# A change to a kernel

A Trainium2 kernel in raw Bass. Each change is traced through the code before it is run; then its result is given, and at the end why.

## The inputs

From the reference program:

~~~python
D_MODEL = 1024
BATCH = 1
SEQ = 256
DEPTH = 1
N_HEADS = 8
HEAD_DIM = 64
ATTN_WIDTH = N_HEADS * HEAD_DIM
IDX_HEADS = 8
IDX_DIM = 64
TOPK_MAX = 256
Q_BLOCK = 128
CONV_CH = 512
CONV_WIDTH = 31
D_FF = -(-8 * D_MODEL // (3 * 256)) * 256
N_MOD = 6
EPS = 1e-6
CHUNK = 64
N_MEM = 256
ROPE_THETA = 10000.0
NEG = -1e30
A_HEADS = 4
A_DK = 64
A_DV = 2 * A_DK
A_QK_W = A_HEADS * 2 * A_DK
A_WIDTH = A_HEADS * A_DV
B_HEADS = 8
B_DH = 64
B_WIDTH = B_HEADS * B_DH
B_LEFT_CHUNKS = 8
B_MAX_REL = 256
X_HEADS = 4
X_DH = D_MODEL // X_HEADS
D_FF_2 = -(-(8 * D_MODEL) // (3 * 256)) * 256
OFF_QA = 0
OFF_KA = OFF_QA + A_QK_W
OFF_VA = OFF_KA + A_QK_W
OFF_QB = OFF_VA + A_WIDTH
OFF_KB = OFF_QB + B_WIDTH
OFF_VB = OFF_KB + B_WIDTH
OFF_GA = OFF_VB + B_WIDTH
OFF_GB = OFF_GA + D_MODEL
IN_COLS = OFF_GB + D_MODEL
_drawn_inputs = setup_inputs
def setup_inputs(seed=0):
    out = dict(first_inputs(seed))
    for name, value in second_inputs(seed + 1).items():
        if name != "x":
            out[name + "_2"] = value
    return out
def setup_inputs(seed=0):
    import zlib
    import numpy as np
    out = dict(_drawn_inputs(seed))
    spreads = {}
    factors = {'norm_mix_g': 4.509,
     'b_dw': 6.16,
     'conv_ln_g': 8.0,
     'conv_ln_b': 8.0,
     'norm_ffn_g': 7.095,
     'lam_q1_2': 8.0,
     'lam_k1_2': 3.133,
     'rel_bias_2': 7.682,
     'norm_cross_g_2': 8.0,
     'norm_mem_g_2': 7.19,
     'lam_q2_2': 3.784,
     'lam_k2_2': 2.764,
     'norm_ffn_g_2': 8.0}
    for name, (base, spread) in spreads.items():
        noise = np.random.default_rng([zlib.crc32(name.encode()), seed]).standard_normal(out[name].shape)
        drawn = base * np.exp(spread * noise) if base else spread * noise
        out[name] = __import__('jax').numpy.asarray(drawn.astype(out[name].dtype))
    for name, factor in factors.items():
        out[name] = (out[name] * factor).astype(out[name].dtype)
    return out
~~~

## The kernel

This version passes the check below. Parts that the changes do not touch are left out, as marked.

~~~python
from contextlib import ExitStack
import concourse.bass as bass
from concourse import mybir
from concourse.alu_op_type import AluOpType as ALU
F32 = mybir.dt.float32
F32R = mybir.dt.float32r
ACT = mybir.ActivationFunctionType
AX_X = mybir.AxisListType.X
P = 128
SEQ = 256
TT = SEQ // P
D = 1024
KD = D // P
W = 512
# ... lines 15 to 27 left out
PIECE = 1024
RAW = 4
RING = 4
IN1 = 5192
IN2 = 5120
C_Q, C_K, C_V, C_QI, C_KI, C_WI, C_U, C_GA, C_GB = 0, 512, 1024, 1536, 2048, 2112, 2120, 3144, 4168
# ... lines 34 to 36 left out
IN1_COLS = (C_U, C_U + W, C_QI, C_Q, C_K, C_V, C_GA, C_GA + W, C_GB, C_GB + W)
IN2_COLS = (E_QB, E_KB, E_QA, E_KA, E_VB)
def constants(np):
# ... lines 40 to 43 left out
    parts["half"] = np.full((P, KD), -0.5)
# ... lines 45 to 52 left out
    cos, sin = np.cos(ang).astype(np.float32), np.sin(ang).astype(np.float32)
    parts["cos"] = np.concatenate([cos, cos], 1).reshape(TT, P, 64).transpose(1, 0, 2).reshape(P, TT * 64)
    parts["sin"] = np.concatenate([-sin, sin], 1).reshape(TT, P, 64).transpose(1, 0, 2).reshape(P, TT * 64)
    at, n = {}, 0
    for name, a in parts.items():
# ... lines 58 to 64 stand in the diff
P_PA, U_PA = 41, 11
P_PC, U_PC = 45, 13
P_OUT1, U_OUT1 = 49, 15
P_FI1, U_FI1 = 57, 17
# ... lines 69 to 81 left out
def block_of(p):
    return (p // 2, p % 2) if p <= P_SMALL else (1 + (p - 1) // 2, (p - 1) % 2)
def pair_blocks(b):
    pairs = [q for p in (P_FI1, P_FI2) for q in range(block_of(p)[0], block_of(p)[0] + 2 * NSLAB_FF + 2)]
# ... lines 86 to 97 stand in the diff
    0, 8, 16, 24, 32, 40, 48, 52, 56, 60, 61
V_ROWS = V_ADA + 48
FILL = (2,) + (1,) * 14 + (0,)
ADA_AT = (0, 1, 2, 7, 8, 9, 10, 11)
MIXED = (("h", E_VA), ("k", W), ("h", E_GA), ("h", E_GA + W), ("h", E_GB), ("h", E_GB + W), ("v", 0))
# ... lines 103 to 106 left out
LOOP_PIECES = sum(FILL2)
AHEAD_PIECES = 4 + sum(AHEAD2)
A1_TAPS = (1,) + (9,) * 10 + (7,)
LATE_TILES = {11: 1, 12: 1, 13: 1, 14: 1, 15: 3}
def filled(n, fill=FILL):
    return sum(fill[:max(n, 0)])
def build(nc, a, out):
# ... lines 114 to 117 left out
    def region(nbytes):
        at = cursor[0]
        cursor[0] += (nbytes + 31) // 32 * 32
        return at
    def sb(name, shape, dtype=F32, at=None):
        n = 4
        for s in shape[1:]:
            n *= s
# ... lines 126 to 132 stand in the diff
    z_at = region(2 * KF * SEQ * 4)
    z = sb("z_projected", [P, TT, IN1], at=z_at)
    xs_z = sb("scaled_rows_early", [P, TT, D], at=z_at)
    ada_start = [sb(f"ada_start{n}", [P, BLK], at=z_at + 8192 * (n + 1)) for n in range(4)]
    f_hi = sb("ff_hi", [P, KF, SEQ], F32R, at=z_at)
    f_lo = sb("ff_lo", [P, KF, SEQ], F32R, at=z_at + KF * SEQ * 4)
    f_at = region(KD * SEQ * 4)
    f_h1 = sb("feature_rows_early", [P, KD, SEQ], at=f_at)
    mem_hi = sb("mem_hi", [P, KD, SEQ], F32R, at=f_at)
    m_at = region(KD * SEQ * 4)
    mem_lo = sb("mem_lo", [P, KD, SEQ], F32R, at=m_at)
    ada_start += [sb("ada_start4", [P, BLK], at=m_at), sb("ada_start5", [P, BLK], at=f_at)]
    g_at = region(2 * D * 4)
# ... lines 146 to 151 left out
    def C(name, lo=0, hi=None):
        c0, c1 = cols[name]
        return const[:, c0 + lo:(c1 if hi is None else c0 + hi)]
# ... lines 155 to 166 left out
    u_at = region(24576)
# ... lines 168 to 188 left out
    w_at = region(14 * 1024)
# ... lines 190 to 205 left out
    k_rows = mem_v = z[:, :, E_QB:E_QB + D]
    merged = z[:, :, 0:D]
    bank = [nc.alloc_psum_tensor(f"bank{i}", [P, W], F32) for i in range(8)]
    def S(name):
        return nc.alloc_semaphore(name)
    raw_landed = [S(f"raw_landed{i}") for i in range(RAW)]
    second_landed = [S(f"second_half_landed{i}") for i in range(RAW)]
    hi_ready, lo_ready, piece_used = S("hi_ready"), S("lo_ready"), S("piece_used")
    acc_free = [S("acc0_free"), S("acc1_free")]
    acc_done = S("acc0_done")
    small_landed = S("small_landed")
    late_landed = S("late_landed")
    final_landed = S("final_landed")
    ada_landed = [S("ada_landed0"), S("ada_landed1")]
    ada_start_landed = [S(f"ada_start_landed{n}") for n in range(8)]
    ada_step = S("ada_step")
    nt = {k: S("norm_" + k) for k in ("sumsq", "mean", "rstd", "rows0", "rows1", "turned", "feat_act",
                                      "feat_dve", "hi", "lo")}
    out_done = S("out_done")
    class Named:
        def __init__(self):
            self.made = {}
        def __getitem__(self, name):
            if name not in self.made:
                self.made[name] = S(name)
            return self.made[name]
    sem = Named()
    FAMILIES = [("attention", ("a1_", "b_", "d_", "x_"),
                 {n: (16, 16, 8, 8) for n in ("scores", "turned", "pT", "pv")}
                 | {"negmax": (0, 0, 0, 8), "max": (16, 16, 16, 8), "exp": (16, 16, 16, 8), "bias": (16, 8, 0, 0), "recip": (1, 1, 16, 2)}),
                ("projection", ("m1_", "m2_", "m3_"),
                 {n: (4, 4, 4) for n in ("merged", "merged_turned", "hi", "lo")}),
# ... lines 238 to 248 left out
    def after(tag, name, value):
        _, tags, counts = family(tag)
        base = sum(counts[name][:tags.index(tag)]) if name in counts else 0
# ... lines 252 to 260 left out
    w2 = {n: a[n].rearrange("o k n -> (o k) n") for n in (
        "w_in", "w_attn_proj", "w_conv_proj", "w_out", "w_ffn_in", "w_ffn_out", "w_ada",
# ... lines 263 to 275 left out
    def ada_count(slab):
        return 8 * slab - sum(pe_tiles(n) for n in range(min(2 * slab, 8)))
# ... lines 278 to 285 left out
    def _(sp):
        sp.dma_start(c_cols[:], a["c"].rearrange("o (k p) -> p (o k)", p=P), allow_slow_non_contiguous=True).then_inc(sem["c_landed"], 16)
        early = cols["half"][1]
        sp.dma_start(const[:, 0:early], const_dram[:, 0:early]).then_inc(sem["const_landed"], 16)
# ... lines 290 to 293 left out
        for name, r, n in rows:
            sp.dma_start(vec_rows[r:r + n, :], a[name].rearrange("o (k p) -> (o k) p", p=P)).then_inc(small_landed, 16)
        sp.dma_start(tap_rows[:], a["w_dw"].rearrange("o t i c -> (o t i) c")).then_inc(small_landed, 16)
        sp.wait_ge(*ada_signal(1))
        sp.dma_start(x[:], a["x"].rearrange("o (t p) d -> p (o t) d", p=P)).then_inc(sem["x_landed"], 16)
# ... lines 299 to 308 stand in the diff
            elif wide == "pair":
                dst = dst.rearrange("p (k h n) -> p k h n", k=4, h=2)
                sp.dma_start(dst[:, :, 1, :], src[1]).then_inc(second_landed[b % RAW], 16)
                dst, src = dst[:, :, 0, :], src[0]
            elif wide == "long":
                dst = dst.rearrange("p (k n) -> p k n", k=2)
                if pair_blocks(b):
                    sp.dma_start(dst[:, 1, :], src[:, 1, :]).then_inc(second_landed[b % RAW], 16)
# ... lines 317 to 319 left out
            sp.dma_start(dst, src).then_inc(raw_landed[b % RAW], 16)
        for j in range(2):
            sp.wait_ge(*ada_signal(6 + j))
            load(j, slab_src(w2["w_in"], 4 * j, IN1_COLS[0]))
        load(2, w2["w_in"].rearrange("(k p) n -> p k n", p=P)[:, :, C_KI:C_U], "small")
        load(3, slab_src(w2["w_in"], 0, IN1_COLS[1]))
        sp.dma_start(const[:, early:], const_dram[:, early:]).then_inc(sem["shapes_landed"], 16)
        load(4, slab_src(w2["w_in"], 4, IN1_COLS[1]))
        for s, c in enumerate(IN1_COLS[2:]):
            for j in range(2):
                load(5 + 2 * s + j, slab_src(w2["w_in"], 4 * j, c))
        sp.dma_start(final_g[:], a["norm_final_g"].partition_broadcast(P)).then_inc(final_landed, 16)
        for n, name in enumerate(("lam_q1_2", "lam_k1_2", "lam_q2_2", "lam_k2_2")):
            sp.dma_start(lam[:, n, :], a[name].rearrange("o d -> (o d)").partition_broadcast(P)).then_inc(late_landed, 16)
        b = 21
        for c in range(2):
            load(b + c, slab_src(w2["w_attn_proj"], 0, c * W))
        for c in range(2):
            load(b + 2 + c, slab_src(w2["w_conv_proj"], 0, c * W))
        b = 25
        for j in range(4):
            load(b + j, slab_src(w2["w_out"], 4 * (j // 2), (j % 2) * W))
        def load_ff(b, win, wout):
            for j in range(2):
                load(b + j, pair_src(win, 4 * j, 0), "pair")
            with sp.Fori(0, 5) as i:
# ... lines 346 to 351 left out
            with sp.Fori(0, 2) as i:
                for j in range(4):
                    load(b + 3 + j, v[:, bass.ds(i * 8 + (6 + 2 * j), 2), :], "long", i, 8)
        sp.wait_ge(sem["conv_lo"], 2)
        sp.dma_start(mem_rows[:], a["mem_2"].rearrange("o (t p) d -> p (o t) d", p=P)).then_inc(sem["mem_landed"], 16)
        load_ff(29, w2["w_ffn_in"], w2["w_ffn_out"])
        rb = a["rel_bias_2"].rearrange("o h r -> (o h) r")
        sp.wait_ge(sem["mem_turned"], 4)
        sp.wait_ge(sem["mem_sumsq"], TT)
        src = bass.AP(tensor=rb.tensor, offset=rb.offset + 1 + P, ap=[[1, P], [2 * SEQ + 1, HEADS], [1, SEQ]])
        sp.dma_start(rel_rows[:], src).then_inc(sem["rel_landed"], 16)
        for j in range(2):
            load(62 + j, slab_src(w2["w_ckv_2"], 4 * j, 0))
        for s, c in enumerate(IN2_COLS):
            for j in range(2):
                load(64 + 2 * s + j, slab_src(w2["w_in_2"], 4 * j, c))
        for m, (kind, c) in enumerate(MIXED):
            for j in range(2):
                load(74 + 2 * m + j, slab_src(w2["w_in_2" if kind == "h" else "w_ckv_2"], 4 * j, c + D * (kind == "v")))
        for n, name in ((88, "w_up_b_2"), (90, "w_up_a_2")):
            for c in range(2):
                load(n + c, slab_src(w2[name], 0, c * W))
        for j in range(4):
            load(92 + j, slab_src(w2["w_out_2"], 4 * (j // 2), (j % 2) * W))
        sp.wait_ge(sem["final1_done"], TT)
        sp.dma_start(final_g[:], a["norm_final_g_2"].partition_broadcast(P)).then_inc(final_landed, 16)
        for c in range(2):
            load(96 + 3 * c, slab_src(w2["w_ckv_2"], 4 * c, D + W))
            for j in range(2):
                load(97 + 3 * c + j, slab_src(w2["w_cq_2"], 4 * j, c * W))
        for j in range(4):
            load(102 + j, slab_src(w2["w_co_2"], 4 * (j // 2), (j % 2) * W))
        load_ff(106, w2["w_gate_up_2"], w2["w_down_2"])
        for t in range(TT):
            for c in range(2):
                cs = slice(c * W, (c + 1) * W)
                sp.wait_ge(sem["result"], 2 * t + c + 1)
                sp.dma_start(out.rearrange("o (t p) d -> p (o t) d", p=P)[:, t, cs], x[:, t, cs]).then_inc(out_done, 16)
        sp.wait_ge(out_done, 16 * TT * 2)
    @block.gpsimd
    def _(pool):
# ... lines 393 to 395 left out
        def ada_block(n):
            if n == 10:
                pool.wait_ge(ada_step, ada_count(4) + 1)
            elif n == 11:
                pool.wait_ge(ada_step, ada_count(4) + 4)
                pool.wait_ge(sem["vec_turned"], 1)
# ... lines 402 to 409 stand in the diff
            pool.wait_ge(nt["mean"], n + 1)
            pool.tensor_tensor(stat[:, 4:6], stat[:, 2:4], C("half", 0, 2), ALU.pow).then_inc(nt["rstd"], 1)
        for n in range(8):
            ada_block(n)
# ... lines 414 to 417 left out
        pool.wait_ge(raw_landed[0], 16)
        for n in range(8, 10):
            ada_block(n)
        gate_bias(2, g_mix)
        for n in range(10, 12):
            ada_block(n)
        pool.wait_ge(nt["lo"], 4 * F_OF[N_H1] + 4)
        for n in range(12, 14):
# ... lines 426 to 432 stand in the diff
        pool.tensor_tensor(stat[:, 62:64], stat[:, 60:62], C("half", 0, TT), ALU.pow).then_inc(sem["ln_rstd"], 1)
        rstd(N_H2)
        pool.wait_ge(nt["lo"], 4 * F_OF[N_H2] + 4)
        for n in range(20, 24):
            ada_block(n)
        pool.wait_ge(sem["mem_mean"], 1)
        pool.tensor_tensor(stat[:, 52:54], stat[:, 50:52], C("half", 0, TT), ALU.pow).then_inc(sem["mem_rstd"], 1)
# ... lines 440 to 442 left out
        pool.tensor_tensor(stat[:, 24:32], stat[:, 16:24], C("half", 0, 8), ALU.pow).then_inc(sem["sub_rstd"], 1)
        rstd(N_CR)
        rstd(N_F2)
        for t in range(TT):
            pool.wait_ge(sem["final2_mean"], t + 1)
            pool.tensor_tensor(stat[:, 6 + t:7 + t], stat[:, 4 + t:5 + t], C("half", 0, 1), ALU.pow)\
                .then_inc(sem["final2_rstd"], 1)
    @block.tensor
    def _(pe):
        def mm3(ps, kt, t, hi, lo, wh, wl, start, stop):
            ts = slice(t * P, (t + 1) * P)
            pe.matmul(ps, hi[:, kt, ts], wh, start=start, stop=False)
            pe.matmul(ps, hi[:, kt, ts], wl, start=False, stop=False)
# ... lines 456 to 473 stand in the diff
                if j == 0 and freed_by is not None:
                    pe.wait_ge(*freed_by)
                elif j == 0 and u >= 2 and hidden is None:
                    pe.wait_ge(acc_free[t], (u - (pair is None) if free is None else free) + i * 2)
# ... lines 478 to 488 stand in the diff
        def slab(p, u, i=0, norm=None, counted=True):
            for j in range(4):
                piece(p + j, u, j, 4, i, 0, norm, counted=counted)
        def turn(n, src):
            for g in range(4):
# ... lines 494 to 496 left out
                for kk in range(2):
                    kt = 2 * g + kk
                    for t in range(TT):
                        last = pe.transpose(bank[4 + g][:, kk * SEQ + t * P:kk * SEQ + (t + 1) * P],
# ... lines 501 to 513 left out
        def turn4(b0, src_cols, src, done, n=CG):
            for g in range((n + 1) // 2):
                for kk in range(min(2, n - 2 * g)):
                    c = src_cols + (2 * g + kk) * P
                    for t in range(TT):
                        last = pe.transpose(bank[b0 + g][:, kk * SEQ + t * P:kk * SEQ + (t + 1) * P],
# ... lines 520 to 562 left out
        pe.wait_ge(lo_ready, P_SMALL + 1)
        pe.wait_ge(sem["mod_copied"], 1)
        pe.wait_ge(sem["vec_copied"], 2)
        sm_hi = w_hi[:, P_SMALL % RING, 0:KD * SMALL].rearrange("p (k n) -> p k n", k=KD)
        sm_lo = w_lo[:, P_SMALL % RING, 0:KD * SMALL].rearrange("p (k n) -> p k n", k=KD)
        out = bank[2 * (U_SMALL % 2)][0:SMALL, 0:SEQ]
        for kt in range(KD):
# ... lines 570 to 573 left out
        last.then_inc(piece_used, 1)
        def reduce_gate(step, slot, b):
            pe.wait_ge(ada_step, step)
            for c in range(2):
                last = pe.matmul(bank[b + c][:], ones, ada_acc[:, slot + c, :], start=True, stop=True)
# ... lines 579 to 586 left out
        def logits(n0, n1):
            for n in range(n0, n1):
# ... lines 589 to 592 left out
                half = slice(64 * (h % 2), 64 * (h % 2) + 64)
                pe.matmul(bank[4 + n % 2][:, 0:keys], qiT[half, h // 2, t * P:(t + 1) * P], kiT[half, 0:keys],
# ... lines 595 to 598 left out
        for s in range(1, 6):
            for j in range(4):
                piece(P_IN1 + 4 * s + j, U_IN1 + s, j, 4)
# ... lines 602 to 643 left out
        def attention(tag, q, k, v_cols, pv_banks, between, first, beside=lambda n: None):
            def scores(n):
                h, t = STEPS[n]
                keys = P * (t + 1)
                half = slice(64 * (h % 2), 64 * (h % 2) + 64)
                if n >= 3:
                    pe.wait_ge(*after(tag, "max", n - 2))
                pe.matmul(score_bank(n)[:, 0:keys], q[half, h // 2, t * P:(t + 1) * P], k[half, h // 2, 0:keys],
# ... lines 652 to 681 left out
        def gate_pieces(n):
            for j in range(max(filled(n), 2), filled(n + 1)):
                piece(P_IN1 + 24 + j, U_IN1 + 6 + j // 4, j % 4, 4, pair=1)
# ... lines 685 to 700 left out
        def last_modulation(scores):
            scores(0)
            scores(1)
            piece(P_IN1 + 24, U_IN1 + 6, 0, 4, pair=1, free=U_IN1 + 5)
            evicted(5)
            piece(P_IN1 + 25, U_IN1 + 6, 1, 4, pair=1)
# ... lines 707 to 710 left out
        def half_columns(p, u, c, ready, kbase):
            for j in range(2):
                piece(p + 2 * c + j, u + c, j, 2, 0, kbase, None, ready)
        def turn_merged(tag, half):
            pe.wait_ge(*after(tag, "merged", TT * (half + 1)))
            for g in (2 * half, 2 * half + 1):
                for kk in range(2):
                    kt = 2 * g + kk
                    for t in range(TT):
                        last = pe.transpose(bank[4 + g][:, kk * SEQ + t * P:kk * SEQ + (t + 1) * P],
                                            z[:, t, kt * P:(kt + 1) * P], ident)
                last.then_inc(event(tag, "merged_turned"), 1)
        def conv_columns(c):
            for j in range(2):
                piece(P_PC + 2 * c + j, U_PC + c, j, 2, ready=(sem["conv_lo"], j + 1), hi=conv_hi, lo=conv_lo)
# ... lines 726 to 744 left out
        def project(p, u, tag, turned=False, meanwhile=None):
            for c in range(2):
                for j in range(2):
                    piece(p + 2 * c + j, u + c, j, 4, 0, 0, None, after(tag, "lo", j + 1))
                if c == 0:
                    turn_merged(tag, 1)
            for t in range(TT):
                for n in range(4):
# ... lines 753 to 761 stand in the diff
                        kt = 2 * j + kk
                        last = mm3(bank[2 * ((u + c) % 2) + t][:], kt, t, a_hi, a_lo, wh[:, kk, :], wl[:, kk, :],
                                   False, kt == KD - 1)
                    if t:
                        last.then_inc(piece_used, 1)
# ... lines 767 to 780 left out
        def feed_forward(p, u, norm, tag, gate_slot=None, last_one=False):
            def turn_hidden(s, wait, i=0):
                pe.wait_ge(*after(tag, "hidden", wait + i * 4))
                for kk in range(2):
                    for t in range(TT):
                        last = pe.transpose(bank[4 + s % 2][:, kk * SEQ + t * P:kk * SEQ + (t + 1) * P],
                                            ff_hid[:, t, kk * P:(kk + 1) * P], ident)
# ... lines 788 to 791 left out
            with pe.Fori(0, 5) as i:
                for s in (1, 2):
                    for j in range(4):
                        piece(p + 4 * s + j, u + s, j, 4, i, hidden=after(tag, "hidden", TT * (s - 1)), counted=False)
                        if j == 1:
# ... lines 797 to 803 stand in the diff
                    for c in range(2):
                        o = pe.matmul(bank[out_bank(t, c)][:], lhs[:, kt, ts], w[:, c * W:(c + 1) * W],
                                      start=(kt == 0 and n == 0), stop=(kt == KF - 1 and n == 2))
                if then is not None:
                    o.then_inc(then, count)
            split = KF - RING
# ... lines 810 to 816 stand in the diff
                output(kt, 0, piece_used)
            for kt in range(2, split):
                if kt == 5 and not last_one:
                    pe.wait_ge(*after(tag, "hidden_lo", NSLAB_FF))
                    pe.wait_ge(sem["mem_landed"], 16)
                    for g in range(4):
                        for kk in range(2):
                            c = 2 * g + kk
                            for t in range(TT):
                                last = pe.transpose(bank[4 + g][:, kk * SEQ + t * P:kk * SEQ + (t + 1) * P],
                                                    mem_rows[:, t, c * P:(c + 1) * P], ident)
                        last.then_inc(sem["mem_turned"], 1)
                if kt == 2:
                    turn_hidden(NSLAB_FF - 1, TT * NSLAB_FF)
# ... lines 831 to 842 stand in the diff
                else:
                    output(kt, 0)
            for kt in range(split, KF):
                output(kt, 1, piece_used)
        feed_forward(P_FI1, U_FI1, N_H2, "f1_", 4)
        for j in range(4):
            if j == 3:
                turn_x(lambda t, k1: (sem["final1_done"], t + 1))
            piece(P_K0 + j, U_K0, j, 4, hi=mem_hi, lo=mem_lo, freed_by=(acc_free[0], U_K0))
# ... lines 852 to 879 left out
        def mixed_piece(j):
            hi, lo = (a_hi, a_lo) if MIXED[j // 4][0] == "h" else (mem_hi, mem_lo)
            piece(P_IN2 + 20 + j, U_IN2 + 5 + j // 4, j % 4, 4, pair=1, hi=hi, lo=lo,
# ... lines 883 to 898 left out
        def d_scores(n):
            h, t = DS[n]
            keys = P * (t + 1)
            for c in range(2):
# ... lines 903 to 905 left out
                half = slice(64 * c, 64 * c + 64)
                last = pe.matmul(bank[D_BANKS[m % len(D_BANKS)]][:, 0:keys], qaT[half, h, t * P:(t + 1) * P],
                                 kaT[half, h, 0:keys], start=True, stop=True)
# ... lines 909 to 953 left out
        def value_piece(j):
            piece(P_V1 + j + 4 * (j // 2), U_V1, j, 4, hi=mem_hi, lo=mem_lo, pair=0, free=U_OUT2 + 1)
        def turn_q(half, b):
            for g in range(2):
                for kk in range(2):
                    kt = 4 * half + 2 * g + kk
                    for t in range(TT):
                        last = pe.transpose(bank[b + g][:, kk * SEQ + t * P:kk * SEQ + (t + 1) * P],
# ... lines 962 to 975 left out
        def x_scores(n):
# ... lines 977 to 982 left out
            for kk in range(2):
                last = pe.matmul(bank[4 + n % 2][:, 0:SEQ], qxT[:, 2 * h + kk, t * P:(t + 1) * P],
                                 mem_kT[:, 2 * h + kk, :], start=(kk == 0), stop=(kk == 1))
# ... lines 986 to 1017 left out
        x_values(len(DS) - 1)
        project(P_CO, U_CO, "m3_", True)
        feed_forward(P_FI2, U_FI2, N_F2, "f2_", last_one=True)
    @block.scalar
# ... lines 1022 to 1039 stand in the diff
            for t in range(TT):
                if pieces_ahead and t in pieces_ahead:
                    conv(*pieces_ahead[t])
                if done is not None:
                    act.wait_ge(*done(t))
                act.activation(junk[:, t, :], src[:, t, :], ACT.Square, accum_out=stat[:, t:t + 1])\
                    .then_inc(nt["sumsq"], 1)
        def rows1(n, src, dst):
            act.wait_ge(nt["rstd"], n + 1)
            act.wait_ge(nt["sumsq"], TT * (n + 1))
            act.activation(dst[:, 1, :], src[:, 1, :], ACT.Copy, scale=stat[:, 5:6]).then_inc(nt["rows1"], 1)
        def features(n, f, gain, shift, first=None):
            fi = F_OF[n]
            def affine(g):
                act.wait_ge(nt["turned"], 4 * fi + g + 1)
                for kk in range(2):
                    kt = 2 * g + kk
                    last = act.activation(f[:, kt, :], bank[4 + g][:, kk * SEQ:(kk + 1) * SEQ], ACT.Identity,
                                          scale=gain[:, kt:kt + 1], bias=shift[:, kt:kt + 1])
                last.then_inc(nt["feat_act"], 1)
            def rounded(g):
                act.wait_ge(nt["feat_dve" if g % 2 else "feat_act"], 2 * fi + g // 2 + 1)
                act.activation(a_hi[:, 2 * g:2 * g + 2, :], f[:, 2 * g:2 * g + 2, :], ACT.Copy).then_inc(nt["hi"], 1)
# ... lines 1063 to 1069 left out
        def features_x(n, gain):
            fi = F_OF[n]
            for g in range(4):
                act.wait_ge(nt["turned"], 4 * fi + g + 1)
                for kk in range(2):
                    kt = 2 * g + kk
                    last = act.activation(a_hi[:, kt, :], bank[4 + g][:, kk * SEQ:(kk + 1) * SEQ], ACT.Copy,
                                          scale=gain[:, kt:kt + 1])
                last.then_inc(nt["hi"], 1)
        def copy_pair(done, n, dst, b, copied):
            act.wait_ge(done, n)
            act.activation(dst, two(b), ACT.Copy).then_inc(copied, 1)
# ... lines 1082 to 1088 left out
        features(N_H1, f_h1, gain1, modT[:, 0:8], P_FIRST)
        def slab_out(p, u, c, func, i=0, pair=None, scaled=False):
            for t in range(TT):
                if t == 0:
                    act.wait_ge(acc_done, u + 1 + i * 2)
                else:
                    act.wait_ge(piece_used, p + 1 + i * 8)
                act.activation(z[:, t, bass.ds(i * (2 * W) + c, W)] if not isinstance(i, int) else z[:, t, c:c + W],
                               bank[2 * (u % 2 if pair is None else pair) + t][:], func,
                               scale=stat[:, 4 + t:5 + t] if scaled else 1.0).then_inc(acc_free[t], 1)
        def softmax_exp(tag, n):
# ... lines 1100 to 1104 left out
            act.activation(p_work[:, n % 2, 0, 0:keys], s_work[:, n % 2, 0, 0:keys], ACT.Exp, scale=-1.0,
                           bias=stat[:, 32 + n % 2:33 + n % 2], accum_out=stat[:, 36 + t * 8 + h:37 + t * 8 + h])\
                .then_inc(event(tag, "exp"), 1)
        def project_slabs(p, u, n):
            for s in range(n):
# ... lines 1110 to 1124 left out
                act.activation(z[:, 0, IN2_COLS[s]:IN2_COLS[s] + W], bank[2 * ((u + s) % 2)][:], ACT.Copy,
                               scale=stat[:, 4:5]).then_inc(acc_free[0], 1)
        def relu(n0, n1):
            for n in range(n0, n1):
# ... lines 1129 to 1132 left out
                act.activation(relu_t[:, n % 2, 0:keys], bank[4 + n % 2][:, 0:keys], ACT.Relu, scale=DH ** -0.5)\
# ... lines 1134 to 1138 left out
        slab_out(P_FIRST + 3, U_FIRST, IN1_COLS[0], ACT.Copy)
        conv(P_SMALL + 4)
        for t in range(TT):
            act.wait_ge(piece_used, P_SMALL + 1)
            act.activation(kiT[0:SMALL, t * P:(t + 1) * P], bank[2 * (U_SMALL % 2)][0:SMALL, t * P:(t + 1) * P], ACT.Copy)\
                .then_inc(acc_free[t], 1)
        for s in range(1, 6):
            for k in range(4):
                conv(P_IN1 + 4 * s + 4 + k)
# ... lines 1148 to 1170 left out
        def softmax_steps(tag, between, weights, started, beside=lambda n: None):
            for n in range(started, 1):
                softmax_exp(tag, n)
            for n, (h, t) in enumerate(STEPS):
# ... lines 1175 to 1181 left out
                act.activation(pT[:, n % 2, 0:t + 1, :], bank[6][:, 0:P * (t + 1)].rearrange("p (k n) -> p k n", k=t + 1),
                               ACT.Copy).then_inc(event(tag, "pT"), 1)
# ... lines 1184 to 1193 left out
        for g in range(2):
            act.wait_ge(sem["y1_turned"], g + 1)
            act.activation(a_hi[:, 2 * g:2 * g + 2, :], two(6 + g), ACT.Copy).then_inc(sem["y1_hi"], 1)
# ... lines 1197 to 1208 left out
        for g in range(CG):
            last = act.activation(conv_in[:, g, 0:SEQ], conv_out[:, g, :], ACT.Silu,
                                  scale=vt[:, V_CLG + g:V_CLG + g + 1], bias=vt[:, V_CLB + g:V_CLB + g + 1])
# ... lines 1212 to 1218 left out
        def merged_hi(tag, half):
            for g in (2 * half, 2 * half + 1):
                act.wait_ge(*after(tag, "merged_turned", g + 1))
                act.activation(a_hi[:, 2 * g:2 * g + 2, :], two(4 + g), ACT.Copy).then_inc(event(tag, "hi"), 1)
# ... lines 1223 to 1243 left out
        def feed_forward(p, u, tag, following, scaled=False):
            def silu(s, i=0):
                act.wait_ge(piece_used, p + 4 * s + 4 + i * 8)
                for t in range(TT):
                    act.activation(ff_act[:, t, :], bank[2 * ((u + s) % 2) + t][:, 0:GW], ACT.Silu,
                                   scale=stat[:, 4 + t:5 + t] if scaled else 1.0)\
                        .then_inc(event(tag, "silu"), 1)
            def hidden_hi(s, dst, i=0):
                act.wait_ge(*after(tag, "hidden_turned", s + 1 + i * 2))
                act.activation(dst, two(4 + s % 2), ACT.Copy).then_inc(event(tag, "hidden_hi"), 1)
# ... lines 1254 to 1293 left out
        for t in range(TT):
            act.wait_ge(*((piece_used, P_K0 + 4) if t else (acc_done, U_K0 + 1)))
# ... lines 1296 to 1305 left out
        def mixed_slab_out(m):
# ... lines 1307 to 1310 left out
            for t in range(TT):
                if t == 0:
                    act.wait_ge(acc_done, U_IN2 + 5 + m + 1)
                else:
                    act.wait_ge(piece_used, P_IN2 + 20 + 4 * m + 4)
                scale = stat[:, 52 + t:53 + t] if kind in "kv" else stat[:, 4 + t:5 + t]
                act.activation(z[:, t, dst:dst + W], bank[2 + t][:], ACT.Copy, scale=scale).then_inc(acc_free[t], 1)
        def mixed_weights(n):
            conv(P_IN2 + 24 + filled(n, AHEAD2), AHEAD2[n])
        def keys_out(n):
            if n in TURN_AT:
                g = TURN_AT.index(n)
                act.wait_ge(sem["t2"], 7 + g)
                act.activation(kaT[:, g, :], bank[6][:, SEQ:2 * SEQ], ACT.Copy).then_inc(sem["t2_copied_act"], 1)
        softmax_steps("b_", mixed_out, mixed_weights, 2, keys_out)
        def d_exp(n):
# ... lines 1327 to 1330 left out
            for c in range(2):
                k = 2 * (n % 2) + c
                act.activation(p_work[:, n % 2, c, 0:keys], s_work[:, n % 2, c, 0:keys], ACT.Exp, scale=-1.0,
# ... lines 1334 to 1336 left out
        for n in range(8):
# ... lines 1338 to 1346 left out
            act.activation(pT[:, n % 2, 0:n % 2 + 1, :], bank[6][:, 0:keys].rearrange("p (k n) -> p k n", k=n % 2 + 1),
                           ACT.Copy).then_inc(event("d_", "pT"), 1)
        mixed_out(24)
        conv(P_IN2 + 20 + AHEAD_PIECES, LOOP_PIECES + 4 - AHEAD_PIECES)
        for g in range(2):
            act.wait_ge(sem["y2_turned"], 1 + g)
            act.activation(a_hi[:, 2 * g:2 * g + 2, :], two(6 + g), ACT.Copy).then_inc(sem["y2_hi"], 1)
        def gate_sigmoid(c0, half=None):
            for c in (c0, c0 + W) if half is None else (c0 + half * W,):
# ... lines 1356 to 1367 left out
        for g in range(2):
            act.wait_ge(sem["ya_feat"], g + 1)
            act.activation(a_hi[:, 4 + 2 * g:6 + 2 * g, :], f_u[:, 2 * g:2 * g + 2, :], ACT.Copy).then_inc(sem["y2_hi"], 1)
# ... lines 1371 to 1382 left out
        def query_out(c):
            act.wait_ge(acc_done, (U_CQ1 if c else U_CQ) + 1)
            act.activation(qx_rows[:, 0, c * W:(c + 1) * W], bank[2][:], ACT.Copy, scale=stat[:, 4:5])\
# ... lines 1386 to 1391 left out
        act.activation(mem_v[:, 0, W:2 * W], bank[0][:], ACT.Copy, scale=stat[:, 52:53]).then_inc(acc_free[0], 1)
        conv(P_CQ1 + 3)
        def x_exp(n):
# ... lines 1395 to 1398 left out
            act.activation(p_work[:, n % 2, 0, :], bank[4 + n % 2][:, 0:SEQ], ACT.Exp, scale=1.0 / 16,
# ... lines 1400 to 1404 left out
        for n in range(8):
# ... lines 1406 to 1410 left out
            act.activation(pT[:, n % 2, :, :], bank[6 + n % 2][:, 0:SEQ].rearrange("p (k n) -> p k n", k=2), ACT.Copy)\
# ... lines 1412 to 1425 left out
        for t in range(TT):
            for c in range(2):
                act.wait_ge(acc_free[t], U_FI2 + c + 1)
                act.activation(xs_u[:, t, c * W:(c + 1) * W], x[:, t, c * W:(c + 1) * W], ACT.Square, scale=1.0 / 32,
                               accum_out=stat[:, 2 * t + c:2 * t + c + 1]).then_inc(sem["final2_squares"], 1)
    @block.vector
# ... lines 1432 to 1442 stand in the diff
        def two(b):
            return bank[b][:].rearrange("p (k n) -> p k n", k=2)
        def mean(n):
            dve.wait_ge(nt["sumsq"], TT * (n + 1))
            dve.tensor_scalar(stat[:, 2:4], stat[:, 0:2], 1.0 / D, EPS, ALU.mult, ALU.add).then_inc(nt["mean"], 1)
# ... lines 1448 to 1450 left out
        def features(n, f, gain, shift, first=None):
            fi = F_OF[n]
            def affine(g):
                dve.wait_ge(nt["turned"], 4 * fi + g + 1)
                for kk in range(2):
                    kt = 2 * g + kk
                    last = dve.tensor_scalar(f[:, kt, :], bank[4 + g][:, kk * SEQ:(kk + 1) * SEQ], gain[:, kt:kt + 1],
                                             shift[:, kt:kt + 1], ALU.mult, ALU.add)
                last.then_inc(nt["feat_dve"], 1)
            def residue(g):
                dve.wait_ge(nt["hi"], 4 * fi + g + 1)
                ks = slice(2 * g, 2 * g + 2)
                dve.tensor_tensor(a_lo[:, ks, :], f[:, ks, :], a_hi[:, ks, :], ALU.subtract).then_inc(nt["lo"], 1)
# ... lines 1464 to 1475 left out
        def features_x(n, gain, p, pieces, second=None):
            fi = F_OF[n]
            for g in range(4):
                dve.wait_ge(nt["hi"], 4 * fi + g + 1)
                for kk in range(2):
                    kt = 2 * g + kk
                    last = dve.scalar_tensor_tensor(out=a_lo[:, kt, :], in0=bank[4 + g][:, kk * SEQ:(kk + 1) * SEQ],
                                                    scalar=gain[:, kt:kt + 1], in1=a_hi[:, kt, :],
                                                    op0=ALU.mult, op1=ALU.subtract)
                last.then_inc(nt["lo"], 1)
# ... lines 1486 to 1492 left out
        def ada_ops(k0, slab, slot, k1=None):
            for k in range(k0, k0 + 2 if k1 is None else k1):
# ... lines 1495 to 1499 left out
                if k == 0:
                    o = dve.tensor_scalar(slot, w, c, None, ALU.mult)
                else:
                    dve.wait_ge(ada_step, ada_count(slab) + k - (pe_tiles(n - 1) if slab < 4 and k >= 4 else 0))
                    o = dve.scalar_tensor_tensor(out=slot, in0=w, scalar=c, in1=slot, op0=ALU.mult, op1=ALU.add)
# ... lines 1505 to 1520 left out
        dve.tensor_tensor(modT[:, 0:16], bank[2][:, 0:16], vt[:, V_ADA:V_ADA + 16], ALU.add).then_inc(sem["mod_copied"], 1)
        dve.wait_ge(sem["mod_copied"], 1)
        dve.scalar_tensor_tensor(out=gain1[:], in0=modT[:, 8:16], scalar=1.0, in1=vt[:, V_MIX:V_MIX + 8],
                                 op0=ALU.add, op1=ALU.mult).then_inc(sem["gains"], 1)
        dve.wait_ge(sem["gains"], 1)
        features(N_H1, f_h1, gain1, modT[:, 0:8], P_FIRST)
        def rope(i, op):
# ... lines 1528 to 1542 left out
            else:
                dve.wait_ge(sem["rope_cos"], i + 1)
                dve.tensor_tensor(heads, heads, turned, ALU.add).then_inc(sem["rope_sum"], 1)
        def lambda_dots():
            dve.wait_ge(late_landed, 64)
            for c in range(2):
                dve.tensor_tensor_reduce(tmp_rows[:, 0, c * DH:(c + 1) * DH], lam[:, 2 * c, :], lam[:, 2 * c + 1, :],
                                         1.0, 0.0, ALU.mult, ALU.add, stat[:, 54 + c:55 + c]).then_inc(sem["lam_dots"], 1)
        def lambda_sum():
            dve.wait_ge(sem["lam_exp"], 1)
            dve.scalar_tensor_tensor(out=stat[:, 58:59], in0=stat[:, 56:57], scalar=0.8 - 0.6, in1=stat[:, 57:58],
                                     op0=ALU.add, op1=ALU.subtract).then_inc(sem["lambda"], 1)
        def band_step(n):
# ... lines 1556 to 1559 left out
            if t == 0:
                if n >= 2:
                    dve.wait_ge(*after("b_", "max", n - 1))
                dve.scalar_tensor_tensor(out=bias_t[:, h % 2, :], in0=rel_rows[:, h, ::-1], scalar=8.0, in1=C("chunk"),
                                         op0=ALU.mult, op1=ALU.add).then_inc(event("b_", "bias"), 1)
# ... lines 1565 to 1571 left out
        def project_slabs(p, u, n):
            for s in range(n):
# ... lines 1574 to 1590 left out
                dve.wait_ge(piece_used, p + 4 * s + 4)
# ... lines 1592 to 1603 left out
        def index_scores(n0, n1):
            dve.wait_ge(sem["shapes_landed"], 16)
            for n in range(n0, n1):
# ... lines 1607 to 1611 left out
                add = C("causal", SEQ - keys) if h == 0 else score[:, t, 0:keys]
                dve.scalar_tensor_tensor(out=score[:, t, 0:keys], in0=relu_t[:, n % 2, 0:keys], scalar=wi_s[:, t, h:h + 1],
                                         in1=add, op0=ALU.mult, op1=ALU.add).then_inc(sem["score_step"], 1)
        taps_done = [0]
        def conv_taps(n):
            for m in range(taps_done[0], min(taps_done[0] + n, CG * TAPS)):
                g, k = m % CG, m // CG
                if k == 0:
                    dve.tensor_scalar(conv_out[:, g, :], conv_in[:, g, 0:SEQ], taps[:, g, 0:1],
                                      vt[:, V_BDW + g:V_BDW + g + 1], ALU.mult, ALU.add).then_inc(sem["conv_done"], 1)
                else:
                    dve.wait_ge(sem["conv_done"], m - CG + 1)
                    dve.scalar_tensor_tensor(out=conv_out[:, g, :], in0=conv_in[:, g, k:k + SEQ], scalar=taps[:, g, k:k + 1],
                                             in1=conv_out[:, g, :], op0=ALU.mult, op1=ALU.add).then_inc(sem["conv_done"], 1)
# ... lines 1626 to 1640 left out
        def top_mask(t):
# ... lines 1642 to 1648 left out
            dve.tensor_tensor(row, row, C("causal", SEQ - keys), ALU.add).then_inc(sem["top_step"], 1)
# ... lines 1650 to 1708 left out
        def selected_bias(n):
# ... lines 1710 to 1713 left out
            dve.scalar_tensor_tensor(out=bias_t[:, n % 2, 0:keys], in0=C("rel", SEQ - keys), scalar=2.0 ** -(h + 1),
                                     in1=score[:, t, 0:keys], op0=ALU.mult, op1=ALU.add).then_inc(event("a1_", "bias"), 1)
# ... lines 1716 to 1771 left out
        def gated_second(p2, u, c_b, tag, ready=None, last=None):
            for c in range(2):
# ... lines 1774 to 1776 left out
                for t in range(TT):
# ... lines 1778 to 1781 left out
                    dve.tensor_tensor(z[:, t, c * W:(c + 1) * W], z[:, t, c * W:(c + 1) * W],
                                      z[:, t, c_b + c * W:c_b + (c + 1) * W], ALU.add).then_inc(event(tag, "merged"), 1)
# ... lines 1784 to 1787 left out
        def merged_lo(tag, half):
            for g in (2 * half, 2 * half + 1):
                dve.wait_ge(*after(tag, "hi", g + 1))
                dve.tensor_tensor(a_lo[:, 2 * g:2 * g + 2, :], two(4 + g), a_hi[:, 2 * g:2 * g + 2, :], ALU.subtract)\
                    .then_inc(event(tag, "lo"), 1)
        def residual(t, c, b, gate, done):
# ... lines 1794 to 1801 left out
            dve.tensor_tensor(xs, src, xs, ALU.add).then_inc(done, 1)
# ... lines 1803 to 1823 left out
        dve.tensor_scalar(stat[:, 60:62], bank[5][:, 0:TT], EPS, None, ALU.add).then_inc(sem["ln_var"], 1)
# ... lines 1825 to 1843 left out
        dve.scalar_tensor_tensor(out=stat[:, 2:4], in0=d_stat[:, 28:30], scalar=EPS, in1=d_stat[:, 30:32],
                                 op0=ALU.add, op1=ALU.add).then_inc(nt["mean"], 1)
# ... lines 1846 to 1848 left out
        dve.scalar_tensor_tensor(out=gain2[:], in0=modT[:, 32:40], scalar=1.0, in1=vt[:, V_FFN:V_FFN + 8],
                                 op0=ALU.add, op1=ALU.mult).then_inc(sem["gains"], 1)
# ... lines 1851 to 1855 left out
        def final_half(t):
            dve.wait_ge(sem["final2_squares"], 2 * t + 2)
            dve.tensor_scalar(stat[:, 4 + t:5 + t], stat[:, 2 * t:2 * t + 1], stat[:, 2 * t + 1:2 * t + 2], EPS,
                              ALU.add, ALU.add).then_inc(sem["final2_mean"], 1)
# ... lines 1860 to 1990 left out
        for t in range(TT):
            for h in range(4):
                ps = bank[t][:, h * P:(h + 1) * P]
# ... lines 1994 to 2003 left out
        dve.tensor_scalar(stat[:, 16:24], d_stat[:, 20:28], 1.0 / P, EPS, ALU.mult, ALU.add).then_inc(sem["sub_mean"], 1)
# ... lines 2005 to 2034 left out
        def query_out(p, c):
            dve.wait_ge(piece_used, p + 4)
# ... lines 2037 to 2044 left out
        dve.wait_ge(piece_used, P_CQ1)
# ... lines 2046 to 2102 left out
~~~

## The check

Each version is built for the chip and then run in the instruction-level simulator with its race detector on. The run must end, and the outputs must be finite and agree with the reference within bounds. A version can fail by a data race, a semaphore race, a deadlock, NaN or inf, wrong values, a read of memory that it has not written, or a refusal by the build. The simulator fills memory that was never written with NaN and refuses most reads of bytes that still belong to an earlier tile.

## Change 1, to the kernel above

~~~diff
--- before.py
+++ after.py
@@ -58,7 +58,7 @@
         at[name] = (n, n + a.shape[1])
         n += a.shape[1]
     return np.ascontiguousarray(np.concatenate(list(parts.values()), 1).astype(np.float32)), at
-NATIVE_FIRST, NATIVE_LAST = 25, 34
+ADDED = tuple(range(25, 35))
 P_FIRST, U_FIRST = 0, 0
 P_SMALL, U_SMALL = 4, 1
 P_IN1, U_IN1 = 1, 1
@@ -86,12 +86,12 @@
     return sum(q <= b and q % RAW == b % RAW for q in pairs) if b in pairs else 0
 def last_piece_of(b):
     return 2 * b + (b < 2)
-def native(p):
-    return NATIVE_FIRST <= p <= NATIVE_LAST
-def split_count(p):
-    return p - min(max(p - NATIVE_FIRST, 0), NATIVE_LAST + 1 - NATIVE_FIRST)
-def slot_freed(p):
-    return max(q for q in range(p) if not native(q) and split_count(q) == split_count(p) - RING) + 1
+def added(p):
+    return p in ADDED
+def added_count(p):
+    return sum(q < p for q in ADDED)
+def residue_count(p):
+    return p - added_count(p)
 N_H1, N_H2, N_FINAL1, N_M2, N_CR, N_F2, N_FINAL2 = range(7)
 F_OF = {N_H1: 0, N_H2: 1, N_M2: 2, N_CR: 3, N_F2: 4}
 V_MIX, V_FFN, V_MIX2, V_CROSS, V_MEM, V_FFN2, V_CLG, V_CLB, V_BDW, V_SUB, V_ADA = \
@@ -126,7 +126,9 @@
         return nc.alloc_sbuf_tensor_at(name, shape, dtype, offset=region(n) if at is None else at)
     raw = sb("raw_weights", [P, RAW, BLK])
     w_hi = sb("w_hi", [P, RING, PIECE], F32R)
-    w_lo = sb("w_lo", [P, RING, PIECE], F32R)
+    lo_at = region(RING * PIECE * 4)
+    w_lo = sb("w_lo", [P, RING, PIECE], F32R, at=lo_at)
+    w_lo_sum = sb("w_lo_sum", [P, RING, PIECE], at=lo_at)
     a_hi = sb("a_hi", [P, KD, SEQ], F32R)
     a_lo = sb("a_lo", [P, KD, SEQ], F32R)
     x = sb("x_residual", [P, TT, D])
@@ -299,10 +301,10 @@
         def load(b, src, wide=None, i=0, step=0):
             if b >= RAW:
                 q = last_piece_of(b - RAW)
-                if native(q):
-                    sp.wait_ge(piece_used, q + 1)
-                else:
-                    sp.wait_ge(lo_ready, split_count(q) + 1 + i * step)
+                if added(q):
+                    sp.wait_ge(sem["negated"], added_count(q) + 1)
+                if not added(q) or not added(q - 1):
+                    sp.wait_ge(lo_ready, residue_count(q) + (not added(q)) + i * step)
             dst = raw[:, b % RAW, :]
             if wide == "small":
                 dst = dst[:, 0:KD * SMALL].rearrange("p (k n) -> p k n", k=KD)
@@ -402,8 +404,6 @@
                 pool.wait_ge(*ada_signal(9))
             elif n >= 12:
                 pool.wait_ge(ada_step, ada_count(n // 2 - 1) + 4 * (n % 2 + 1))
-            if n == 17:
-                pool.wait_ge(piece_used, NATIVE_LAST + 1)
             pool.dma_start(ada_buffer(n).rearrange("p (k n) -> p k n", k=4),
                            slab_src(w2["w_ada"], 4 * (n % 2), (n // 2) * W)).then_inc(ada_signal(n)[0], 16)
         def rstd(n):
@@ -426,7 +426,15 @@
             ada_block(n)
         pool.wait_ge(sem["wi_turned"], 1)
         pool.dma_start(kiT[DH:2 * DH, :], kiT[0:DH, :]).then_inc(sem["ki_doubled"], 16)
-        for n in range(14, 20):
+        for n in range(14, 18):
+            ada_block(n)
+        for p in ADDED:
+            s, j = (p - P_IN1) // 4, (p - P_IN1) % 4
+            pool.wait_ge(sem["negated"], added_count(p) + 1)
+            pool.dma_start(w_lo_sum[:, p % RING, :].rearrange("p (k n) -> p k n", k=2),
+                           w2["w_in"].rearrange("(k p) n -> p k n", p=P)[:, 2 * j:2 * j + 2, IN1_COLS[s]:IN1_COLS[s] + W],
+                           accum_op=ALU.add).then_inc(sem["added"], 16)
+        for n in range(18, 20):
             ada_block(n)
         gate_bias(5, g_ffn)
         pool.wait_ge(sem["ln_var"], 1)
@@ -456,18 +464,17 @@
             return pe.matmul(ps, lo[:, kt, ts], wh, start=False, stop=stop)
         def piece(p, u, j, n, i=0, kbase=0, norm=None, ready=None, hidden=None, pair=None, counted=True, free=None,
                   hi=a_hi, lo=a_lo, freed_by=None):
-            if native(p):
-                b, half = block_of(p)
-                pe.wait_ge(raw_landed[b % RAW], 16 * (b // RAW + 1))
+            if added(p):
+                pe.wait_ge(sem["added"], 16 * (added_count(p) + 1))
             else:
-                pe.wait_ge(lo_ready, split_count(p) + 1 + i * 8)
+                pe.wait_ge(lo_ready, residue_count(p) + 1 + i * 8)
             if norm is not None:
                 pe.wait_ge(nt["lo"], 4 * F_OF[norm] + j + 1)
             if ready is not None:
                 pe.wait_ge(*ready)
             if j == 0 and hidden is not None:
                 pe.wait_ge(hidden[0], hidden[1] + i * 4)
-            slot = split_count(p) % RING
+            slot = p % RING
             wh = w_hi[:, slot, :].rearrange("p (k n) -> p k n", k=2)
             wl = w_lo[:, slot, :].rearrange("p (k n) -> p k n", k=2)
             for t in range(TT):
@@ -478,11 +485,7 @@
                 for kk in range(2):
                     kt = 2 * j + kk
                     ps = bank[2 * (u % 2 if pair is None else pair) + t][:]
-                    if native(p):
-                        w = raw[:, b % RAW, half * PIECE + kk * W:half * PIECE + (kk + 1) * W]
-                        last = pe.matmul(ps, f_h1[:, kt, t * P:(t + 1) * P], w, start=(kt == 0), stop=(kt == 2 * n - 1))
-                    else:
-                        last = mm3(ps, kbase + kt, t, hi, lo, wh[:, kk, :], wl[:, kk, :], kt == 0, kt == 2 * n - 1)
+                    last = mm3(ps, kbase + kt, t, hi, lo, wh[:, kk, :], wl[:, kk, :], kt == 0, kt == 2 * n - 1)
                 if t == 0 and j == n - 1 and counted:
                     last.then_inc(acc_done, 1)
             last.then_inc(piece_used, 1)
@@ -753,9 +756,9 @@
                     c, j = n // 2, 2 + n % 2
                     q = p + 4 + n
                     if t == 0:
-                        pe.wait_ge(lo_ready, split_count(q) + 1)
+                        pe.wait_ge(lo_ready, residue_count(q) + 1)
                         pe.wait_ge(*after(tag, "lo", j + 1))
-                    slot = split_count(q) % RING
+                    slot = q % RING
                     wh = w_hi[:, slot, :].rearrange("p (k n) -> p k n", k=2)
                     wl = w_lo[:, slot, :].rearrange("p (k n) -> p k n", k=2)
                     for kk in range(2):
@@ -797,7 +800,7 @@
                             turn_hidden(s - 1, TT * s, i)
             p += 4 * NSLAB_FF
             def output(kt, t, then=None, count=1):
-                slot = split_count(p + kt) % RING
+                slot = (p + kt) % RING
                 wh, wl = w_hi[:, slot, :], w_lo[:, slot, :]
                 ts = slice(t * P, (t + 1) * P)
                 for n, (lhs, w) in enumerate(((f_hi, wh), (f_hi, wl), (f_lo, wh))):
@@ -810,7 +813,7 @@
             pe.wait_ge(*after(tag, "hidden", TT * (NSLAB_FF - 1)))
             pe.wait_ge(*after(tag, "hidden_lo", 1))
             for kt in range(2):
-                pe.wait_ge(lo_ready, split_count(p + kt) + 1)
+                pe.wait_ge(lo_ready, residue_count(p + kt) + 1)
                 output(kt, 1)
             pe.wait_ge(*after(tag, "hidden", TT * NSLAB_FF))
             for kt in range(2):
@@ -831,12 +834,12 @@
                 if kt == 16 and gate_slot is not None:
                     pe.wait_ge(sem["mem_lo"], 4)
                     reduce_gate(ada_count(12), gate_slot, 6).then_inc(sem["ada_reduced"], 1)
-                pe.wait_ge(lo_ready, split_count(p + kt) + 1)
+                pe.wait_ge(lo_ready, residue_count(p + kt) + 1)
                 pe.wait_ge(*after(tag, "hidden_lo", kt // 2 + 1))
                 output(kt, 0)
                 output(kt, 1, piece_used)
             for kt in range(split, KF):
-                pe.wait_ge(lo_ready, split_count(p + kt) + 1)
+                pe.wait_ge(lo_ready, residue_count(p + kt) + 1)
                 pe.wait_ge(*after(tag, "hidden_lo", kt // 2 + 1))
                 if kt == KF - 1:
                     output(kt, 0, acc_done, 2)
@@ -1022,18 +1025,19 @@
     def _(act):
         def conv(p, n=1, i=0):
             for q in range(p, p + n):
-                if native(q):
-                    continue
                 b, half = block_of(q)
-                slot = split_count(q) % RING
+                slot = q % RING
                 act.wait_ge(raw_landed[b % RAW], 16 * (b // RAW + 1) + i * 16)
                 if pair_blocks(b):
                     act.wait_ge(second_landed[b % RAW], 16 * pair_blocks(b) + i * 16)
                 if q >= RING:
-                    act.wait_ge(piece_used, slot_freed(q) + i * 8)
+                    act.wait_ge(piece_used, q - RING + 1 + i * 8)
                 m = KD * SMALL if q == P_SMALL else PIECE
                 act.activation(w_hi[:, slot, 0:m], raw[:, b % RAW, half * PIECE:half * PIECE + m], ACT.Copy)\
                     .then_inc(hi_ready, 1)
+                if added(q):
+                    act.activation(w_lo[:, slot, :], raw[:, b % RAW, half * PIECE:(half + 1) * PIECE], ACT.Copy, scale=-1.0)\
+                        .then_inc(sem["negated"], 1)
         def two(b):
             return bank[b][:].rearrange("p (k n) -> p k n", k=2)
         def sumsq(n, src, junk, done=None, pieces_ahead=None):
@@ -1432,11 +1436,11 @@
     def _(dve):
         def conv(p, n=1, i=0):
             for q in range(p, p + n):
-                if native(q):
+                if added(q):
                     continue
                 b, half = block_of(q)
-                slot = split_count(q) % RING
-                dve.wait_ge(hi_ready, split_count(q) + 1 + i * 8)
+                slot = q % RING
+                dve.wait_ge(hi_ready, q + 1 + i * 8)
                 m = KD * SMALL if q == P_SMALL else PIECE
                 dve.tensor_tensor(w_lo[:, slot, 0:m], raw[:, b % RAW, half * PIECE:half * PIECE + m],
                                   w_hi[:, slot, 0:m], ALU.subtract).then_inc(lo_ready, 1)
~~~

### Trace

1. Hunks in order.
 - `ADDED` = pieces 25..34 replaces the native range.
 - `added_count` and `residue_count` replace `split_count` and `slot_freed`.
 - `w_lo_sum` is an F32 view over the bytes of `w_lo`.
 - SP's `load` waits on `negated` for added pieces.
 - `ada_block` loses the wait `piece_used >= 35` at n == 17.
 - Pool issues blocks 14..17, then ten accumulating DMAs into `w_lo_sum` that increment `added`, then blocks 18 and 19.
 - PE's `piece` waits on `added`, uses slot `p % RING`, and always runs `mm3`.
 - `project` and `output` use the new slot and count.
 - ACT's `conv` takes every piece and, for added ones, also writes the negated copy.
 - DVE's `conv` skips added pieces and waits `hi_ready >= q + 1`.

2. Arithmetic of an added piece. ACT writes `w_hi`, then `w_lo[:, slot, :]` from the same raw bytes with `scale=-1.0`. Both outputs are F32R, so the second is the negated rounded value. The DMA adds the original weight, which leaves w - w_hi, the residue DVE would have subtracted. Is the DMA legal? It is issued from Pool, and the Trainium skill's DMA page gives accumulation to that path. Both sides are fp32, because the alias `w_lo_sum` has the default dtype, so nothing casts. `w_lo` and `w_lo_sum` share `lo_at`, shape and pitch, so the addresses agree. Every byte the DMA reads was written by ACT.

3. Addresses of the sources. For p=25, s=(25-1)//4=6, j=0: rows k 0..1 of `IN1_COLS[6]`, which is `C_GA`. For p=32, s=7, j=3: k 6..7 of `C_GA + W`. For p=34, s=8, j=1: k 2..3 of `C_GB`. PE calls `piece(P_IN1 + 24 + j, ..., j % 4, ...)`, the same j. The ten pieces match their weights. Each element is named once.

4. Counts. `residue_count(24)`=24, `residue_count(25)`=25, `residue_count(35)`=25, `residue_count(40)`=30. DVE increments `lo_ready` for pieces 0..24 and then 35 onwards, so piece 35 is increment 26 and PE waits 26. ACT increments `hi_ready` for every piece, so DVE at q=35 waits 36. Inside the loops, eight pieces per trip add `i * 8` to both. These close.

5. Ring reuse. Piece 29 takes slot 1, used by 25. ACT waits `piece_used >= 29 - 4 + 1` = 26, reached when 25 is consumed. Piece 35 takes slot 3, used by 31; ACT waits 32, and DVE follows through `hi_ready`. Piece 25 replaces 21 and waits 22. Since slots are now plain p % 4 everywhere, `project` and `output` agree with the writers.

6. Raw reuse. Blocks 13..17 hold 25..34. Load b=17 has q=`last_piece_of(13)`=26, waits `negated >= 2`, and skips `lo_ready` because 25 and 26 are both added. Negation 26 is the last ACT read of that slot, and ACT is a strict FIFO. Load b=18 waits `negated >= 4`. Load b=22 has q=36, not added, and waits `lo_ready >= residue_count(36) + 1` = 27, which is piece 36's increment. No overwrite is open.

7. The removed wait at n == 17. Could it have protected a late reader? The native branch read `f_h1` up to piece 34, and that branch is gone. The printed readers of `f_h1` are then `features`, and Pool waits `nt["lo"]` for N_H1 before block 12. `ada_buffer` is left out, so the exact buffer cannot be named, but the reader visibly tied to that wait has disappeared.

8. `a_hi`/`a_lo` for pieces 25..34. The old code used them for 35..40, later on PE, so the H1 features must still be there then. The added pieces read the same contents earlier.

9. Can Pool reach its loop in time? Blocks 14..17 wait `ada_step` at `ada_count(6)+4`, `ada_count(6)+8`, `ada_count(7)+4`, `ada_count(7)+8`. PE meets piece 25 in `last_modulation`, after `scores(0)` and `scores(1)`. If DVE performs slab 7's operations only inside attention steps that need later PE work, then PE waits on `added`, Pool on `ada_step`, and DVE on PE. `ADA_AT` holds 0, 1, 2, 7, ..., which may index those steps, but its use and DVE's order are left out. A cycle is possible and cannot be settled from the printed lines.

10. The new semaphore. Pool runs, for each p: `pool.wait_ge(sem["negated"], added_count(p) + 1)`, then a DMA with `.then_inc(sem["added"], 16)`. PE waits `16 * (added_count(p) + 1)`. Is DMA k complete before DMA k+1 is issued? Pool's only wait between them is on ACT's negation of the next piece.

11. ACT's loop `for s in range(1, 6)` reaches `conv(P_IN1 + 4 * s + 4 + k)`, at s=5 pieces 25, 26, 27 and 28. Their waits are `piece_used >= 22, 23, 24, 25`, all met by pieces before 25. None needs `added`. So `negated` can stand at 4 before PE consumes piece 25. Pool may then issue DMAs for 25, 26, 27 and 28 with nothing between them, all incrementing `added`.

12. PE's first wait is `added >= 16`. The skill's DMA page says a DMA's 16 increments come from engines that finish independently, and warns that with two DMAs in flight on one semaphore, early completions of the later one can fill the count of the earlier. Eleven increments from piece 25 and five from piece 26 satisfy the wait while part of slot 1 still holds the negated value.

13. Does one Pool queue order them? The same page says DMAs through one queue are not ordered in completion, and asks for one semaphore per in-flight slot. `raw_landed` and `second_landed` are made one per slot, and `load` waits for the consumer before reusing a slot. `ada_landed` is a pair whose blocks wait on `ada_step` from n = 10 on. `added` has neither. For piece 29, ACT's wait `piece_used >= 26` does not reduce the flight to one DMA.

14. The overlapped DMAs target different ring slots, so the accumulates do not collide with each other. The harm is PE's read of a slot whose wait was met by another DMA's increments: first a wait that different increments can meet, with an unordered SBUF read behind it.

15. Weighing. The arithmetic, addresses, counts and slot reuse hold. The firmest fault is the shared `added` semaphore with several DMAs in flight, met at the first gate pieces. A Pool-PE-DVE cycle at blocks 14..17 is the second possibility and depends on omitted lines; if present, it would stop the run before the first accumulating DMA. A pass remains possible if the check takes one queue's DMAs as completing in order. The forecast is a semaphore race on `added`.

Verdict before the run: it fails with a semaphore race (chance of passing: 27 in 100).

### Result

The version read memory that it had not written, or went out of bounds.

~~~text
RuntimeError: Attempt to read data for sbuf tensor w_lo_sum_52 (id: 9) accessed memory that's potentially conflicting with
  - w_lo_51 (line 126, 
~~~

## Trying a fix

The cut message names `w_lo_sum` as the tensor read and `w_lo` as the conflict; line 126 is the allocation in `sb`. The accumulating DMA is the printed instruction that reads `w_lo_sum`. In change 1, ACT writes the negated slot through `w_lo`, so its bytes belong to `w_lo` when the DMA reads its destination. If ACT wrote through `w_lo_sum` instead, PE would make the same slip, reading `w_lo`. The repair passes the bytes over by writes: ACT writes the exact negation of `w_hi` through `w_lo_sum`, and after the DMA Pool copies the slot in place into F32R `w_lo`. Raw bytes no longer serve, since unrounded negation would cancel to zero. Pool's wait before that copy also keeps one DMA at a time on `added`, against step 12's race.

~~~diff
--- before.py
+++ after.py
@@ -435,4 +435,6 @@
                            w2["w_in"].rearrange("(k p) n -> p k n", p=P)[:, 2 * j:2 * j + 2, IN1_COLS[s]:IN1_COLS[s] + W],
                            accum_op=ALU.add).then_inc(sem["added"], 16)
+            pool.wait_ge(sem["added"], 16 * (added_count(p) + 1))
+            pool.tensor_copy(w_lo[:, p % RING, :], w_lo_sum[:, p % RING, :]).then_inc(sem["rounded"], 1)
         for n in range(18, 20):
             ada_block(n)
@@ -466,5 +468,5 @@
                   hi=a_hi, lo=a_lo, freed_by=None):
             if added(p):
-                pe.wait_ge(sem["added"], 16 * (added_count(p) + 1))
+                pe.wait_ge(sem["rounded"], added_count(p) + 1)
             else:
                 pe.wait_ge(lo_ready, residue_count(p) + 1 + i * 8)
@@ -1037,5 +1039,6 @@
                     .then_inc(hi_ready, 1)
                 if added(q):
-                    act.activation(w_lo[:, slot, :], raw[:, b % RAW, half * PIECE:(half + 1) * PIECE], ACT.Copy, scale=-1.0)\
+                    act.wait_ge(hi_ready, q + 1)
+                    act.activation(w_lo_sum[:, slot, :], w_hi[:, slot, :], ACT.Copy, scale=-1.0)\
                         .then_inc(sem["negated"], 1)
         def two(b):
~~~

Every read of a slot now uses the name that last wrote it, and PE waits for Pool's copy, one increment per added piece. `hi_ready` stands at q + 1 when ACT waits, so that wait closes. Risks are the in-place copy across two names, one more semaphore, and an order between Pool, DVE and PE that rests on left-out lines. Pool reached its first accumulating DMA in the failed run, which makes an earlier cycle unlikely. A pass is likelier than not. Chance of passing: 70 in 100.

The patched version passed the check.

The run confirms the patched version as a whole; it was not run on a chip. The patch cures the refused read: ACT, the DMA and Pool each write the bytes under the name read next. `hi_ready` need not stand at q + 1 when ACT starts to wait; the wait closes because ACT's own copy just ahead of it gives that increment on completion. The patch gives up any overlap among the ten accumulating DMAs and adds a Pool pass per piece. No run tested the `rounded` wait or the one-at-a-time order alone, and PE's read of `w_lo` was never itself refused.

## Why change 1 failed

The check refuses most reads of bytes that still belong to another tile, and a shared address does not change the owner. The Trainium skill's DMA page says an accumulating DMA reads its destination and writes it later, so its destination counts as a read. Before the change the slot had one name, written by DVE and read by PE.

For this read only the checker objects: the offset and pitch are the same, and `pool.wait_ge(sem["negated"], added_count(p) + 1)` orders it after ACT's write.

The trace in hindsight. Step 2 went wrong. It found that "`w_lo` and `w_lo_sum` share `lo_at`, shape and pitch, so the addresses agree" and that "Every byte the DMA reads was written by ACT". Both sentences hold, but the step assumed that they suffice, and did not ask under which name ACT wrote.

Step 15 therefore ranked the semaphore first. Steps 10 to 13 still describe a real hazard: with four DMAs in flight on `added`, piece 26's increments are ordered neither after PE's first wait nor after the increments it counts. No run showed the simulator's view of it alone. The patched version lacks it, because Pool waits for each DMA's full count before it issues the next.

Step 9's cycle before the first accumulating DMA did not happen: the refused read can only come after Pool has issued blocks 14 to 17. The patched version keeps that Pool order.

To carry over. When a change lays a second tensor over existing bytes, check under which name each read's bytes were last written, counting an accumulating DMA's destination as a read.
